# A change to a kernel

A Trainium2 kernel in Tile. Each change is traced through the code before it is run; then its result is given, and at the end why.

## The inputs

From the reference program:

~~~python
D_MODEL = 1024
BATCH = 1
SEQ = 1024
DEPTH = 1
SB_HEADS = 8
SB_HEAD_DIM = 128
SB_WIDTH = SB_HEADS * SB_HEAD_DIM
SB_BLOCK = 128
GDN_HEADS = 8
GDN_HEAD_DIM = 128
GDN_WIDTH = GDN_HEADS * GDN_HEAD_DIM
GDN_CONV = 4
GDN_CHUNK = 64
PEER_HEADS = 8
PEER_N_KEYS = 128
PEER_N_EXPERTS = PEER_N_KEYS * PEER_N_KEYS
PEER_D_KEY = 256
PEER_HALF = PEER_D_KEY // 2
PEER_TOPK = 16
PEER_TOKEN_BLOCK = 128
IN_WIDTH = 3 * SB_WIDTH + 3 * GDN_WIDTH + GDN_WIDTH + 2 * GDN_HEADS + 2 * D_MODEL
EPS = 1e-6
kernel_name = "hybrid_stickbreak_gdn_peer_block"
_drawn_inputs = setup_inputs
def setup_inputs(seed: int = 0) -> dict:
    key = jax.random.key(seed)
    ks = jax.random.split(key, 20)
    f32 = jnp.float32
    nrm = lambda k, shape, scale: jax.random.normal(k, shape, f32) * scale
    gain = lambda k, shape: 1.0 + 0.02 * jax.random.normal(k, shape, f32)
    dt = jnp.exp(jax.random.uniform(ks[7], (DEPTH, GDN_HEADS), f32, np.log(1e-3), np.log(1e-1)))
    return {
        "x": jax.random.normal(ks[0], (BATCH, SEQ, D_MODEL), f32),
        "mix_norm_w": gain(ks[1], (DEPTH, D_MODEL)),
        "w_in": nrm(ks[2], (DEPTH, D_MODEL, IN_WIDTH), D_MODEL ** -0.5),
        "sb_q_norm_w": gain(ks[3], (DEPTH, SB_HEAD_DIM)),
        "sb_k_norm_w": gain(ks[4], (DEPTH, SB_HEAD_DIM)),
        "gdn_conv_w": nrm(ks[5], (DEPTH, GDN_CONV, 3 * GDN_WIDTH), GDN_CONV ** -0.5),
        "gdn_a_log": jnp.log(jax.random.uniform(ks[6], (DEPTH, GDN_HEADS), f32, 1.0, 16.0)),
        "gdn_dt_bias": dt + jnp.log(-jnp.expm1(-dt)),
        "gdn_out_norm_w": gain(ks[8], (DEPTH, GDN_HEAD_DIM)),
        "w_branch_sb": nrm(ks[9], (DEPTH, SB_WIDTH, D_MODEL), SB_WIDTH ** -0.5),
        "w_branch_gdn": nrm(ks[10], (DEPTH, GDN_WIDTH, D_MODEL), GDN_WIDTH ** -0.5),
        "w_out": nrm(ks[11], (DEPTH, D_MODEL, D_MODEL), D_MODEL ** -0.5),
        "ffn_norm_w": gain(ks[12], (DEPTH, D_MODEL)),
        "peer_w_q": nrm(ks[13], (DEPTH, D_MODEL, PEER_HEADS * PEER_D_KEY), D_MODEL ** -0.5),
        "peer_keys1": nrm(ks[14], (DEPTH, PEER_HEADS, PEER_N_KEYS, PEER_HALF), PEER_HALF ** -0.5),
        "peer_keys2": nrm(ks[15], (DEPTH, PEER_HEADS, PEER_N_KEYS, PEER_HALF), PEER_HALF ** -0.5),
        "peer_u": nrm(ks[16], (DEPTH, PEER_N_EXPERTS, D_MODEL), D_MODEL ** -0.5),
        "peer_v": nrm(ks[17], (DEPTH, PEER_N_EXPERTS, D_MODEL), PEER_TOPK ** -0.5),
    }
def setup_inputs(seed=0):
    import zlib
    import numpy as np
    out = dict(_drawn_inputs(seed))
    spreads = {}
    factors = {'mix_norm_w': 2.896,
     'sb_q_norm_w': 7.777,
     'sb_k_norm_w': 7.49,
     'gdn_out_norm_w': 4.96,
     'ffn_norm_w': 24.874}
    for name, (base, spread) in spreads.items():
        noise = np.random.default_rng([zlib.crc32(name.encode()), seed]).standard_normal(out[name].shape)
        drawn = base * np.exp(spread * noise) if base else spread * noise
        out[name] = __import__('jax').numpy.asarray(drawn.astype(out[name].dtype))
    for name, factor in factors.items():
        out[name] = (out[name] * factor).astype(out[name].dtype)
    return out
~~~

## The kernel

This version passes the check below. Parts that the changes do not touch are left out, as marked.

~~~python
from contextlib import ExitStack, contextmanager
import numpy as np
import concourse.bass as bass
import concourse.tile as tile
from concourse import mybir
F32 = mybir.dt.float32
F32R = mybir.dt.float32r
BF16 = mybir.dt.bfloat16
I32 = mybir.dt.int32
U32 = mybir.dt.uint32
AF = mybir.ActivationFunctionType
OP = mybir.AluOpType
AX = mybir.AxisListType
PSUM = bass.MemoryType.PSUM
DRAM = bass.MemoryType.DRAM
P = 128
D = 1024
S = 1024
H = 8
TH = 512
NTB = TH // P
GT = 32
KD = D // P
CB = 256
EPS = 1e-6
PACE = dict(sb=1.1, gdn=1.8, logits=2.5, merge=4.0, out=1.5, route=1.0, table=0, dense=5.0)
NEG = -1e30
C_Q, C_K, C_V = 0, 1024, 2048
C_GQ, C_GK, C_GV, C_GZ = 3072, 4096, 5120, 6144
C_BA = 7168
C_GS, C_GG = 7184, 8208
class Block:
    def __init__(self, tc, ins, out):
        self.tc, self.nc, self.i, self.out, self.tok, self.turn = tc, tc.nc, ins, out, 0, 0
        self.rows, self.due = None, 0.0
    @contextmanager
    def later(self, n):
        self.tc.cur_priority += n
        yield
        self.tc.cur_priority -= n
    def acts(self, ins):
        self.tc.stamp_issue_order_token(ins.ins, f"acttab{self.tok}")
    def back_to_exp(self):
        self.acts(self.nc.scalar.preload_act_table_set("natural_log_exp_and_others"))
        self.tok += 1
    def split(self, hi, lo, src, scale=None):
        nc = self.nc
        if scale is None:
            nc.scalar.copy(hi, src)
            nc.vector.tensor_tensor(lo, src, hi.bitcast(F32), op=OP.subtract)
        else:
            nc.scalar.activation(hi, src, AF.Copy, scale=scale)
            nc.vector.scalar_tensor_tensor(lo, src, scale, hi.bitcast(F32), op0=OP.mult, op1=OP.subtract)
    def mm3(self, out, l, r, first, last):
        mm = self.nc.tensor.matmul
        mm(out, l[0], r[0], start=first, stop=False)
        mm(out, l[0], r[1], start=False, stop=False)
        mm(out, l[1], r[0], start=False, stop=last)
    def rsqrt(self, out, x, pool, n):
        nc = self.nc
        a = pool.tile([P, n], F32, name="rs_a")
        nc.scalar.activation(a, x, AF.Ln)
        nc.scalar.activation(a, a, AF.Exp, scale=-0.5)
        b = pool.tile([P, n], F32, name="rs_b")
        nc.vector.tensor_tensor(b, a, a, op=OP.mult)
        nc.vector.tensor_tensor(b, b, x, op=OP.mult)
        nc.vector.tensor_scalar(b, b, -0.5, 1.5, op0=OP.mult, op1=OP.add)
        nc.vector.tensor_tensor(out, a, b, op=OP.mult)
    def load_w(self, src, c0, n=CB):
        hi = self.wp.tile([P, KD, n], F32R, name="w_hi")
        lo = self.wp.tile([P, KD, n], F32R, name="w_lo")
        for k0 in range(0, KD, 4):
            raw = self.wraw.tile([P, 4, n], F32, name="w_raw")
            self.nc.sync.dma_start(raw, src[k0 * P:(k0 + 4) * P, c0:c0 + n].rearrange("(k p) n -> p k n", p=P))
            for k in range(k0, k0 + 4, 2):
                self.split(hi[:, k:k + 2], lo[:, k:k + 2], raw[:, k - k0:k - k0 + 2])
        return hi, lo
    def pzt(self, shape):
        self.turn ^= 1
        return self.pz.tile(shape, F32, name=f"pz{self.turn}")
    def proj_T(self, out, w, x, j):
        for k in range(KD):
            self.mm3(out, [a[:, k, j * P:(j + 1) * P] for a in w], [a[:, k] for a in x], k == 0, k == KD - 1)
    def proj_N(self, out, w, x, tb):
        for k in range(KD):
            self.mm3(out, [a[:, k, tb * P:(tb + 1) * P] for a in x], [a[:, k] for a in w], k == 0, k == KD - 1)
    def consts(self, cp, cg, cm, tp):
        nc, i = self.nc, self.i
        jp = tp.tile([P, P], I32, name="jp")
        nc.gpsimd.iota(jp, pattern=[[1, P]], base=0, channel_multiplier=-1)
        self.ident = cp.tile([P, P], F32, name="ident")
        nc.vector.tensor_scalar(self.ident, jp, 0.0, None, op0=OP.is_equal)
        self.identr = cm.tile([P, P], F32R, name="identr")
        nc.vector.tensor_scalar(self.identr, jp, 0.0, None, op0=OP.is_equal)
        self.strict = cm.tile([P, P], BF16, name="strict")
        nc.vector.tensor_scalar(self.strict, jp, 0.0, None, op0=OP.is_gt)
        self.tri_incl = cm.tile([P, P], F32, name="tri_incl")
        nc.vector.tensor_scalar(self.tri_incl, jp, 0.0, None, op0=OP.is_ge)
        self.neg_excl = cm.tile([P, P], BF16, name="neg_excl")
        nc.vector.tensor_scalar(self.neg_excl, jp, 0.0, NEG, op0=OP.is_lt, op1=OP.mult)
        self.negr_strict = cm.tile([P, P], F32R, name="negr_strict")
        nc.vector.tensor_scalar(self.negr_strict, jp, 0.0, NEG, op0=OP.is_le, op1=OP.mult)
        self.ntri = cm.tile([P, P], F32R, name="ntri")
        nc.vector.tensor_scalar(self.ntri, jp, 0.0, -1.0, op0=OP.is_le, op1=OP.mult)
        self.nones = cm.tile([P, P], F32R, name="nones")
        nc.vector.tensor_scalar(self.nones, jp, 1000.0, -1.0, op0=OP.is_le, op1=OP.mult)
        self.ones = cm.tile([P, P], F32, name="ones")
        nc.vector.memset(self.ones, 1.0)
        pp = tp.tile([P, P], I32, name="pp")
        nc.gpsimd.iota(pp, pattern=[[0, P]], base=0, channel_multiplier=1)
        jj = tp.tile([P, P], I32, name="jj")
        nc.gpsimd.iota(jj, pattern=[[1, P]], base=0, channel_multiplier=0)
        pq = tp.tile([P, 1], I32, name="pq")
        nc.vector.tensor_copy(pq, pp[:, 0:1])
        jj0 = tp.tile([P, P], I32, name="jj0")
# ... lines 116 to 118 left out
        for l in range(7):
            m = cm.tile([P, P], BF16, name=f"lev{l}")
            nc.vector.tensor_single_scalar(jj, pp, l, op=OP.logical_shift_right)
            nc.vector.tensor_scalar(m, jj, 1.0, -1.0, op0=OP.is_equal, op1=OP.mult)
            nc.vector.tensor_tensor(m, m, self.strict, op=OP.mult)
            self.lev.append(m)
        def col(name, src, n):
            t = cm.tile([P, n], F32, name=name)
            nc.sync.dma_start(t, src)
            return t
        self.qw = col("qw", i["sb_q_norm_w"].rearrange("o p -> p o"), 1)
        nc.vector.tensor_scalar(self.qw, self.qw, float(P) ** -0.5, None, op0=OP.mult)
        self.kw = col("kw", i["sb_k_norm_w"].rearrange("o p -> p o"), 1)
        self.gow = col("gow", i["gdn_out_norm_w"].rearrange("o p -> p o"), 1)
        self.convw = cm.tile([P, 4, 24], F32, name="convw")
        for t in range(4):
            nc.sync.dma_start(self.convw[:, t], i["gdn_conv_w"][0, t].rearrange("(k p) -> p k", p=P))
        self.dtb = cm.tile([P, H], F32, name="dtb")
        nc.sync.dma_start(self.dtb, i["gdn_dt_bias"].to_broadcast([P, H]))
        self.nega = cm.tile([P, H], F32, name="nega")
        nc.sync.dma_start(self.nega, i["gdn_a_log"].to_broadcast([P, H]))
        nc.scalar.activation(self.nega, self.nega, AF.Exp)
        nc.vector.tensor_scalar(self.nega, self.nega, -1.0, None, op0=OP.mult)
        it = tp.tile([P, 16], I32, name="it16")
        nc.gpsimd.iota(it, pattern=[[1, 16]], base=0, channel_multiplier=0)
        self.iota16 = cp.tile([P, 16], F32, name="iota16")
        nc.vector.tensor_copy(self.iota16, it)
        rows = tp.tile([P, 4], F32, name="rows")
        pf = tp.tile([P, 1], F32, name="pf")
# ... lines 148 to 151 left out
        pm = tp.tile([P, 1], I32, name="pm")
        nc.vector.tensor_single_scalar(pm, pq, 31, op=OP.bitwise_and)
        nc.vector.tensor_copy(pf, pm)
        it3 = tp.tile([P, GT], I32, name="it32")
        nc.gpsimd.iota(it3, pattern=[[1, GT]], base=0, channel_multiplier=0)
        self.sel = cg.tile([P, GT], F32, name="sel")
        nc.vector.tensor_copy(self.sel, it3)
        nc.vector.tensor_scalar(self.sel, self.sel, pf, None, op0=OP.is_equal)
        jc = tp.tile([P, P], F32, name="jc")
        nc.vector.tensor_scalar(jc, jj0, -64.0, None, op0=OP.add)
        self.selv = cg.tile([P, P], F32, name="selv")
# ... lines 163 to 166 left out
        it2 = tp.tile([P, P], I32, name="it128")
        nc.gpsimd.iota(it2, pattern=[[1, P]], base=0, channel_multiplier=0)
        self.iota128 = cp.tile([P, P], F32, name="iota128")
        nc.vector.tensor_copy(self.iota128, it2)
        self.ef = {b: [cg.tile([P, P], F32, name=f"ef{b}_{t}") for t in range(2)] for b in self.dense_blks}
        self.gate = [(cg if b in self.ef else cp).tile([P, P], F32, name=f"gate{b}") for b in range(S // P)]
        self.expert = {b: cp.tile([P, P], I32, name=f"expert{b}") for b in range(S // P) if b not in self.ef}
        self.state = cm.tile([P, H, P], F32, name="state")
        nc.vector.memset(self.state, 0.0)
        self.halo = cm.tile([P, 24, 3], F32, name="halo")
        nc.vector.memset(self.halo, 0.0)
    def norm_in(self, half, hx, pool):
        nc = self.nc
        wrow = pool.tile([P, D], F32, name="mixw")
        nc.sync.dma_start(wrow, self.i["mix_norm_w"].to_broadcast([P, D]))
        for tb in range(NTB):
            t0 = half * TH + tb * P
            x = pool.tile([P, D], F32, name="xin", bufs=2)
            nc.sync.dma_start(x, self.i["x"][0, t0:t0 + P, :])
            self.norm_T(hx, x, wrow, tb, pool)
    def sb_qk(self, hx, pair, col):
        nc, pool = self.nc, self.pj
        w = self.load_w(self.i["w_in"][0], col + pair * CB)
        ss = pool.tile([P, NTB, 2], F32, name="qk_ss")
        junk = pool.tile([P, P], F32, name="qk_junk", bufs=1)
        nat = pool.tile([P, 2, NTB, P], F32, name="pj")
        for tb in range(NTB):
            if tb % 2 == 0:
                ps2 = self.pmm.tile([P, 2, 2, P], F32, name="mm")
# ... lines 196 to 203 left out
        r = pool.tile([P, NTB, 2], F32, name="qk_r")
        self.rsqrt(r.rearrange("p a b -> p (a b)"), ssf, pool, NTB * 2)
        for tb in range(NTB):
            for h in range(2):
                nc.scalar.activation(nat[:, h, tb], nat[:, h, tb], AF.Copy, scale=r[:, tb, h:h + 1])
        return nat
    def sb_qk_T(self, nat, wcol, o):
        nc = self.nc
        for h in range(2):
            ps = self.pmm.tile([P, NTB, P], F32, name="mm")
            for tb in range(NTB):
                nc.tensor.transpose(ps[:, tb], nat[:, h, tb], self.ident)
            nc.scalar.activation(o[:, h], ps.rearrange("p a b -> p (a b)"), AF.Copy, scale=wcol)
    def sb_v(self, hx, pair, v):
        w = self.load_w(self.i["w_in"][0], C_V + pair * CB)
        for tb in range(NTB):
            if tb % 2 == 0:
                ps2 = self.pmm.tile([P, 2, CB], F32, name="mm")
            self.proj_N(ps2[:, tb % 2], w, hx, tb)
            if tb % 2 == 1:
                self.nc.scalar.copy(v[:, tb - 1:tb + 1], ps2)
    def sb_attend(self, half, head, q, kts, vs):
        nc, pool, mm = self.nc, self.ch, self.nc.tensor.matmul
        nb = len(kts)
        po = self.pc.tile([P, TH], F32, name="pc")
        pc = self.pc.tile([P, TH], F32, name="pc")
        for j in reversed(range(nb)):
# ... lines 231 to 235 left out
            pz = self.pzt([P, TH])
            mm(pz[:, c0:], kts[j], q[:, c0:], start=True, stop=True)
            t = pool.tile([P, TH], F32, name="sb_t", bufs=3)
            nc.scalar.activation(t[:, c0:], pz[:, c0:], AF.Abs)
            nc.scalar.activation(t[:, c0:], t[:, c0:], AF.Exp, scale=-1.0)
            nc.scalar.activation(t[:, c0:], t[:, c0:], AF.Ln, bias=1.0)
            nc.vector.scalar_tensor_tensor(t[:, c0:], pz[:, c0:], 0.0, t[:, c0:], op0=OP.max, op1=OP.add)
            if diag:
                nc.vector.tensor_tensor(t[:, c0:d1], t[:, c0:d1], self.strict, op=OP.mult)
            hi = pool.tile([P, TH], F32R, name="sb_hi", bufs=3)
            lo = pool.tile([P, TH], F32R, name="sb_lo", bufs=3)
# ... lines 247 to 251 left out
            a = pool.tile([P, TH], F32, name="sb_a", bufs=3)
# ... lines 253 to 263 left out
        o = pool.tile([P, TH], F32, name="sb_a", bufs=3)
        nc.scalar.copy(o, po)
        nc.sync.dma_start(self.o_sb[half][head], o)
    def sb_proj(self, half, hx, pair):
        nc = self.nc
        B = self.qkv.tile([P, 8, TH], F32, name="qkv")
# ... lines 270 to 280 left out
    def sb_pair(self, half, pair, kqv):
        nc = self.nc
        k, q, v = kqv
        for h in range(2):
            kts = [k[:, h, j * P:(j + 1) * P] for j in range(NTB)]
            vs = [v[:, j, h * P:(h + 1) * P] for j in range(NTB)]
            if half:
                ko = self.ch.tile([P, TH], F32, name="ko", bufs=2)
                nc.sync.dma_start(ko, self.k_old[pair][:, h])
                vo = self.ch.tile([P, NTB, P], F32, name="vo", bufs=2)
# ... lines 291 to 294 left out
    def mixers(self, half, hx):
        tp = lambda name, bufs: self.tc.tile_pool(name=name, bufs=bufs, reuse_waits="tile")
        with self.tc.tile_pool(name="pj", bufs=2, side="right", reuse_waits="tile") as self.pj, tp("qkv", 2) as self.qkv, \
                tp("gg", 1) as gg:
            nxt = self.sb_proj(half, hx, 0)
            with tp("sc", 2) as self.ch:
                for pair in range(H // 2):
                    cur = nxt
                    with self.later(2000):
                        if pair < H // 2 - 1:
                            nxt = self.sb_proj(half, hx, pair + 1)
                        else:
                            G = self.gdn_gates(half, hx, gg)
                            nxt = self.gdn_proj(half, hx, 0)
                    self.sb_pair(half, pair, cur)
            with tp("gc", 2) as self.ch:
                for pair in range(H // 2):
                    cur = nxt
# ... lines 313 to 319 left out
    def gdn_gates(self, half, hx, pool):
# ... lines 321 to 323 left out
        ps = self.pmm.tile([P, TH], F32, name="mm")[0:16]
        for k in range(KD):
            self.mm3(ps, [a[:, k] for a in w], [a[:, k] for a in hx], k == 0, k == KD - 1)
        bT = self.pj.tile([P, 2 * TH], F32, name="pj")[0:16, 0:TH]
        nc.scalar.copy(bT, ps)
        ps = self.pmm.tile([P, NTB, 16], F32, name="mm")
        for tb in range(NTB):
            nc.tensor.transpose(ps[:, tb], bT[:, tb * P:(tb + 1) * P], self.ident[0:16, 0:16])
        t = lambda nm: pool.tile([P, NTB, H], F32, name=nm)
        f = lambda a: a.rearrange("p a b -> p (a b)")
        a, e, beta, g = t("g_a"), t("g_e"), t("g_beta"), t("g_g")
        nc.scalar.activation(beta, ps[:, :, 0:H], AF.Exp, scale=-1.0)
        nc.vector.tensor_scalar(beta, beta, 1.0, None, op0=OP.add)
        nc.vector.reciprocal(beta, beta)
        nc.vector.tensor_tensor(a, ps[:, :, H:16], self.dtb[:, None, :].to_broadcast([P, NTB, H]), op=OP.add)
        nc.scalar.activation(e, a, AF.Abs)
        nc.scalar.activation(e, e, AF.Exp, scale=-1.0)
        nc.scalar.activation(e, e, AF.Ln, bias=1.0)
        nc.vector.scalar_tensor_tensor(a, a, 0.0, e, op0=OP.max, op1=OP.add)
        nc.vector.tensor_tensor(g, a, self.nega[:, None, :].to_broadcast([P, NTB, H]), op=OP.mult)
        ps2 = self.pmm.tile([P, 2, n], F32, name="mm")
        nc.tensor.matmul(ps2[:, 0], self.tri_incl, f(g), start=True, stop=True)
        nc.tensor.matmul(ps2[:, 1], self.ones, f(g), start=True, stop=True)
        G = {"beta": beta}
        G["gc"], G["ngc"], G["wk"], G["eg"], G["egl"] = t("gc"), t("ngc"), t("wk"), t("eg"), t("egl")
        nc.vector.tensor_copy(f(G["gc"]), ps2[:, 0])
        nc.vector.tensor_scalar(f(G["ngc"]), ps2[:, 0], -1.0, None, op0=OP.mult)
        nc.vector.tensor_tensor(f(G["wk"]), ps2[:, 1], f(G["gc"]), op=OP.subtract)
        nc.scalar.activation(f(G["wk"]), f(G["wk"]), AF.Exp)
        nc.scalar.activation(f(G["eg"]), f(G["gc"]), AF.Exp)
        nc.scalar.activation(f(G["egl"]), ps2[:, 1], AF.Exp)
        G["neg_eg"] = t("neg_eg")
        nc.vector.tensor_scalar(f(G["neg_eg"]), f(G["eg"]), -1.0, None, op0=OP.mult)
        return G
    def gdn_proj(self, half, hx, pair):
        nc, pool = self.nc, self.pj
        B = self.qkv.tile([P, 8, TH], F32, name="qkv")
        for n, col in enumerate((C_GQ, C_GK, C_GV, C_GZ)):
            w = self.load_w(self.i["w_in"][0], col + pair * CB)
            for h in range(2):
                ps = self.pmm.tile([P, TH], F32, name="mm")
# ... lines 365 to 368 left out
                else:
                    blk = n * H + pair * 2 + h
                    x = pool.tile([P, 2 * TH], F32, name="pj")[:, 0:3 + TH]
# ... lines 372 to 374 left out
                    cw = lambda t: self.convw[:, t, blk:blk + 1]
                    nc.scalar.activation(y, ps, AF.Copy, scale=cw(3))
                    for t in range(3):
                        nc.vector.scalar_tensor_tensor(y, x[:, t:t + TH], cw(t), y, op0=OP.mult, op1=OP.add)
# ... lines 379 to 381 left out
    def gdn_head(self, half, head, G, r):
        nc, pool, mm = self.nc, self.ch, self.nc.tensor.matmul
        qT, kT, vT, sz = r["q"], r["k"], r["v"], r["z"]
        f = lambda a: a.rearrange("p a b -> p (a b)")
        tb_sl = lambda a, c: a[:, c * P:(c + 1) * P]
        col = lambda nm, c: G[nm][:, c, head:head + 1]
        W = lambda nm, **kw: pool.tile([P, NTB, P], F32, name=nm, **kw)
        pg = lambda: self.pz.tile([P, NTB, P], F32, name=f"pz{head % 2}")
        pn = pg()
        pn2 = f(pn)[:, 0:8]
        for a, src in enumerate((qT, kT)):
            sq = W("g_TN").rearrange("p a b -> p (a b)")
            nc.scalar.activation(sq, src, AF.Square)
            for c in range(NTB):
                mm(pn2[:, a * 4 + c:a * 4 + c + 1], tb_sl(sq, c), self.ones[:, 0:1], start=True, stop=True)
        T = lambda nm: pool.tile([P, NTB], F32, name=nm)
        nrm = pool.tile([P, 8], F32, name="g_nrm")
        nc.vector.tensor_scalar(nrm, pn2, EPS, None, op0=OP.add)
        tq, tk = nrm[:, 0:4], nrm[:, 4:8]
        rk, rho, r2, br2, brr = T("g_rk"), T("g_rho"), T("g_r2"), T("g_br2"), None
        self.rsqrt(rk, tk, pool, NTB)
        nc.vector.tensor_tensor(rho, rk, tk, op=OP.mult)
        nc.vector.reciprocal(r2, tk)
        nc.vector.tensor_tensor(br2, r2, G["beta"][:, :, head], op=OP.mult)
        px = pg()
        for c in range(NTB):
            mm(px[:, c], col("gc", c).to_broadcast([P, P]), self.ident, start=True, stop=True)
        dec = W("g_dec")
        nc.vector.tensor_tensor(dec, px, self.neg_excl[:, None, :].to_broadcast([P, NTB, P]), op=OP.add)
        for c in range(NTB):
            nc.scalar.activation(dec[:, c], dec[:, c], AF.Exp, bias=col("ngc", c))
        pk = pg()
        for c in range(NTB):
            mm(pk[:, c], tb_sl(kT, c), tb_sl(kT, c), start=True, stop=True)
        MT = W("g_MT")
        for c in range(NTB):
            nc.vector.scalar_tensor_tensor(MT[:, c], pk[:, c], br2[:, c:c + 1], dec[:, c], op0=OP.mult, op1=OP.mult)
        M = W("g_M")
        p3 = pg()
        for c in range(NTB):
            nc.tensor.transpose(p3[:, c], MT[:, c], self.ident)
        nc.scalar.copy(M, p3)
        lev = lambda l: self.lev[l][:, None, :].to_broadcast([P, NTB, P])
        X, TT = MT, W("g_TT")
        nc.vector.tensor_tensor(X, MT, lev(0), op=OP.mult)
        nc.vector.tensor_tensor(TT, X, self.ident[:, None, :].to_broadcast([P, NTB, P]), op=OP.add)
        TN = W("g_TN")
        X = X[:, 0:2].rearrange("p c d -> p (c d)").rearrange("p (c d) -> p c d", c=NTB)
        for l in range(1, 7):
# ... lines 431 to 434 left out
            for c in range(NTB):
                nc.tensor.transpose(p4[:, c], TT[:, c], self.ident)
            nc.scalar.copy(TN, p4)
            p5 = pg()[:, 0:2].rearrange("p c d -> p (c d)").rearrange("p (c d) -> p c d", c=NTB)
            for c in range(NTB):
                mm(p5[:, c], M[:, c], odd(TT[:, c]), start=True, stop=True)
            n = lev.shape[1]
            r4 = lambda a: a.rearrange("p c (b s) -> p c b s", s=1 << l)
            nc.vector.tensor_tensor(r4(X), r4(p5), lev[:, None].to_broadcast([P, NTB, n, 1 << l]), op=OP.mult)
            p6 = pg()[:, 0:2].rearrange("p c d -> p (c d)").rearrange("p (c d) -> p c d", c=NTB)
            for c in range(NTB):
                mm(p6[:, c], TN[:, c], X[:, c], start=True, stop=True)
            to = odd(f(TT))
            nc.vector.tensor_tensor(to, cmp(p6), to, op=OP.add)
            self.gather("gdn")
        pq = pg()
        for c in range(NTB):
            mm(pq[:, c], tb_sl(kT, c), tb_sl(qT, c), start=True, stop=True)
        at = W("g_at", bufs=1)
        nc.vector.tensor_tensor(at, pq, dec, op=OP.mult)
        kn, vn = W("g_kn", bufs=1), W("g_vn", bufs=1)
        p1 = pg()
        for c in range(NTB):
            nc.tensor.transpose(p1[:, c], tb_sl(kT, c), self.ident)
        for c in range(NTB):
            nc.scalar.activation(kn[:, c], p1[:, c], AF.Copy, scale=col("wk", c))
        p2 = pg()
        for c in range(NTB):
            nc.tensor.transpose(p2[:, c], tb_sl(vT, c), self.ident)
        for c in range(NTB):
            nc.scalar.activation(vn[:, c], p2[:, c], AF.Copy, scale=rho[:, c:c + 1])
        St = self.state[:, head]
        o = dec
        for c in range(NTB):
            ps = self.pc.tile([P, 2, P], F32, name="pc")
            mm(ps[:, 0], tb_sl(kT, c), St, start=True, stop=True)
            mm(ps[:, 1], tb_sl(qT, c), St, start=True, stop=True)
            R = pool.tile([P, P], F32, name="g_R")
            nc.vector.scalar_tensor_tensor(R, ps[:, 0], col("neg_eg", c), vn[:, c], op0=OP.mult, op1=OP.add)
            o1 = pool.tile([P, P], F32, name="g_o1")
            nc.scalar.activation(o1, ps[:, 1], AF.Copy, scale=col("eg", c))
            ps = self.pc.tile([P, P], F32, name="pc")
            mm(ps, TT[:, c], R, start=True, stop=True)
            u = pool.tile([P, P], F32, name="g_u")
            nc.scalar.activation(u, ps, AF.Copy, scale=br2[:, c:c + 1])
            ps = self.pc.tile([P, 2, P], F32, name="pc")
            mm(ps[:, 0], kn[:, c], u, start=True, stop=True)
            mm(ps[:, 1], at[:, c], u, start=True, stop=True)
            nc.vector.scalar_tensor_tensor(St, St, col("egl", c), ps[:, 0], op0=OP.mult, op1=OP.add)
            nc.vector.tensor_tensor(o[:, c], ps[:, 1], o1, op=OP.add)
            self.gather("gdn")
        m = T("g_m")
        jk = pool.tile([P, P], F32, name="g_o1")
        for c in range(NTB):
            nc.scalar.activation(jk, o[:, c], AF.Square, accum_out=m[:, c:c + 1])
        t2, fr = T("g_t2"), T("g_fr")
        nc.vector.tensor_scalar(t2, tq, EPS * P, None, op0=OP.mult)
        nc.vector.scalar_tensor_tensor(t2, m, 1.0 / P, t2, op0=OP.mult, op1=OP.add)
        self.rsqrt(fr, t2, pool, NTB)
        nc.vector.tensor_tensor(o, o, fr[:, :, None].to_broadcast([P, NTB, P]), op=OP.mult)
        p7 = pg()
        for c in range(NTB):
            nc.tensor.transpose(p7[:, c], o[:, c], self.ident)
        ot = sz
        nc.vector.scalar_tensor_tensor(ot, f(p7), self.gow, sz, op0=OP.mult, op1=OP.mult)
        nc.sync.dma_start(self.o_gdn[half][head], ot)
    def gate_logits(self, half, hx):
        nc = self.nc
        for br, gcol in enumerate((C_GS, C_GG)):
            for c in range(D // CB):
                w = self.load_w(self.i["w_in"][0], gcol + c * CB)
                for j in range(2):
                    ps = self.pmm.tile([P, TH], F32, name="mm")
                    self.proj_T(ps, w, hx, j)
                    y = self.pj.tile([P, 2 * TH], F32, name="pj")[:, 0:TH]
                    nc.scalar.copy(y, ps)
                    nc.sync.dma_start(self.gl_d[half][br][c * 2 + j], y)
                    self.gather("logits")
    def merge(self, half, mg, pool):
        nc = self.nc
        part = pool.tile([P, KD, TH], F32, name="part")
        for br, (osrc, wname) in enumerate(((self.o_sb, "w_branch_sb"), (self.o_gdn, "w_branch_gdn"))):
            o = [pool.tile([P, KD, TH], F32R, name=f"o{a}") for a in range(2)]
            for h in range(H):
                raw = pool.tile([P, TH], F32, name="o_raw", bufs=3)
                nc.sync.dma_start(raw, osrc[half][h])
                self.split(o[0][:, h], o[1][:, h], raw)
            for c in range(D // CB):
                wb = self.load_w(self.i[wname][0], c * CB)
                for j in range(2):
                    k = c * 2 + j
                    th = pool.tile([P, TH], F32, name="th", bufs=4)
                    nc.sync.dma_start(th, self.gl_d[half][br][k])
                    self.acts(nc.scalar.activation(th, th, AF.Sigmoid))
                    pb = self.pmm.tile([P, TH], F32, name="mm")
# ... lines 530 to 532 left out
                    else:
                        nc.vector.tensor_tensor(th, pb, th, op=OP.mult)
                        nc.vector.tensor_tensor(th, th, part[:, k], op=OP.add)
                        self.split(mg[0][:, k], mg[1][:, k], th)
                    self.gather("merge")
            self.back_to_exp()
    def out_proj(self, half, mg, x2):
# ... lines 540 to 543 left out
        for c in range(D // CB):
            w = self.load_w(self.i["w_out"][0], c * CB)
            for tb in range(NTB):
                if tb % 2 == 0:
                    ps2 = self.pmm.tile([P, 2, CB], F32, name="mm")
# ... lines 549 to 552 left out
    def keys_T(self, kp):
        nc = self.nc
        kt = kp.tile([P, H, 2, P], F32, name="kt")
        for t, nm in enumerate(("peer_keys1", "peer_keys2")):
            raw = kp.tile([P, H, P], F32, name="kraw", bufs=2)
            nc.sync.dma_start(raw, self.i[nm][0].rearrange("h n d -> n h d"))
            for h0 in range(0, H, 4):
                ps = self.pzt([P, 4, P])
                for h in range(4):
                    nc.tensor.transpose(ps[:, h], raw[:, h0 + h], self.ident)
                nc.scalar.copy(kt[:, h0:h0 + 4, t], ps)
        nc.sync.dma_start(self.keys_d, kt)
    def ffn_norm(self, half, x2, hx, pool):
        nc = self.nc
        wrow = pool.tile([P, D], F32, name="ffnw")
        nc.sync.dma_start(wrow, self.i["ffn_norm_w"].to_broadcast([P, D]))
        for tb in range(NTB):
            h2 = self.norm_T(hx, x2[:, tb], wrow, tb, pool)
            nc.sync.dma_start(self.h2_d[half * NTB + tb], h2)
            nc.sync.dma_start(self.x2_d[half * NTB + tb], x2[:, tb])
            if half * NTB + tb in self.hd_d:
                for a in range(2):
                    nc.sync.dma_start(self.hd_d[tb][a], hx[a][:, :, tb * P:(tb + 1) * P].bitcast(F32))
    def norm_T(self, hx, x, wrow, tb, pool):
        nc = self.nc
        h = pool.tile([P, D], F32, name="n_h", bufs=2)
        ss = pool.tile([P, 1], F32, name="n_ss", bufs=2)
        nc.scalar.activation(h, x, AF.Square, accum_out=ss)
        nc.vector.tensor_scalar(ss, ss, 1.0 / D, EPS, op0=OP.mult, op1=OP.add)
        r = pool.tile([P, 1], F32, name="n_r", bufs=2)
        self.rsqrt(r, ss, pool, 1)
        nc.vector.scalar_tensor_tensor(h, x, r, wrow, op0=OP.mult, op1=OP.mult)
        for k0 in range(0, KD, 4):
            ps = self.pzt([P, 4, P])
            for k in range(4):
                nc.tensor.transpose(ps[:, k], h[:, (k0 + k) * P:(k0 + k + 1) * P], self.ident)
            self.split(*[a[:, k0:k0 + 4, tb * P:(tb + 1) * P] for a in hx], ps)
        return h
    def top16(self, v, ix, s):
        nc = self.nc
        nc.vector.max(v[:, 0:8], s)
        nc.vector.max_index(ix[:, 0:8], v[:, 0:8], s)
        nc.vector.match_replace(s, v[:, 0:8], s, -3.0e38)
        nc.vector.max(v[:, 8:16], s)
        nc.vector.max_index(ix[:, 8:16], v[:, 8:16], s)
    def route(self, half, hx, pool):
        nc, mm = self.nc, self.nc.tensor.matmul
        K = 16
        v = [self.rb.tile([P, 2, H, K], F32, name="r_v", bufs=4) for _ in range(NTB)]
        ix = [self.rb.tile([P, 2, H, K], U32, name="r_ix", bufs=4) for _ in range(NTB)]
        for h in range(H):
            w = self.load_w(self.i["peer_w_q"][0], h * CB)
            q = []
            for t in range(2):
                ps = self.pmm.tile([P, TH], F32, name="mm")
                self.proj_T(ps, w, hx, t)
                qt = pool.tile([P, TH], F32, name="r_q", bufs=3)
                nc.scalar.copy(qt, ps)
                q.append(qt)
            for tb in range(0, NTB, 2):
                ps = self.pzt([P, 2, 2, P])
                for u in range(2):
                    for t in range(2):
                        mm(ps[:, u, t], q[t][:, (tb + u) * P:(tb + u + 1) * P], self.keysT[:, h, t],
                           start=True, stop=True)
                s = pool.tile([P, 2, 2, P], F32, name="r_s", bufs=2)
                nc.scalar.copy(s, ps)
# ... lines 620 to 624 left out
    def route_block(self, half, tb, v, ix):
        nc = self.nc
        K = 16
# ... lines 628 to 630 left out
        cand = pool.tile([P, H, P], F32, name="r_scr")[:, :, 0:112]
        nc.vector.tensor_tensor(cand[:, :, 0:64].rearrange("p h (i j) -> p h i j", j=16),
                                v[:, 0, :, 0:4, None].to_broadcast([P, H, 4, 16]),
                                v[:, 1, :, None, :].to_broadcast([P, H, 4, 16]), op=OP.add)
        nc.vector.tensor_tensor(cand[:, :, 64:112].rearrange("p h (i j) -> p h i j", j=4),
                                v[:, 0, :, 4:16, None].to_broadcast([P, H, 12, 4]),
                                v[:, 1, :, None, 0:4].to_broadcast([P, H, 12, 4]), op=OP.add)
        cv = pool.tile(B3, F32, name="r_cv")
        c = pool.tile(B3, U32, name="r_c")
# ... lines 640 to 644 left out
        gs = pool.tile([P, H], F32, name="r_gs")
# ... lines 646 to 648 left out
        T = lambda nm, dt=F32: pool.tile(B3, dt, name=nm)
# ... lines 650 to 657 left out
        tab = pool.tile([P, 2, H, K], F32, name="r_tab")
        nc.vector.scalar_tensor_tensor(tab.rearrange("p t h k -> p (t h) k"), ix.rearrange("p t h k -> p (t h) k"),
                                       1.0 / 256, self.iota16[:, None, :].to_broadcast([P, 2 * H, K]),
                                       op0=OP.mult, op1=OP.add)
        HH = H // 2
        B4 = [P, HH, K, K]
        e = []
        for t in range(2):
            et = T(f"r_f{'ab'[t]}")
            for h0 in (0, HH):
                hs = slice(h0, h0 + HH)
                oh = pool.tile([P, D], F32, name="r_scr").rearrange("p (h k j) -> p h k j", h=HH, k=K)
                nc.vector.tensor_tensor(oh, tab[:, t, hs, None, :].to_broadcast(B4),
                                        fi[t][:, hs, :, None].to_broadcast(B4), op=OP.subtract)
                nc.vector.tensor_reduce(et[:, hs], oh, axis=AX.X, op=OP.min, apply_absolute_value=True)
            e.append(et)
        if blk in self.ef:
            for t in range(2):
# ... lines 676 to 680 left out
    def gate_consts(self, pool):
        nc = self.nc
        self.R = pool.tile([P, GT, P], F32R, name="gt_R")
        nc.vector.tensor_tensor(self.R, self.sel[:, :, None].to_broadcast([P, GT, P]),
                                self.selv[:, None, :].to_broadcast([P, GT, P]), op=OP.mult)
        self.L = [pool.tile([P, P], F32R, name=f"gt_L{a}") for a in range(2)]
        for L in self.L:
            nc.vector.tensor_scalar(L, self.iota128, 0.0, 1.0, op0=OP.mult, op1=OP.add)
    def gate_table(self, n, blk, pool):
        nc, mm = self.nc, self.nc.tensor.matmul
        ps = self.pzt([P, 2, P])
        for a, src in enumerate((self.ef[blk][0], self.gate[blk])):
            nc.tensor.transpose(ps[:, a], src, self.ident)
        tr = pool.tile([P, 3, P], F32, name="gt_tr", bufs=2)
        nc.scalar.copy(tr[:, 0:2], ps)
        nc.vector.tensor_scalar(tr[:, 2], tr[:, 1], -1.0, None, op0=OP.mult)
        er = pool.tile([P, 2, P], F32R, name="gt_er", bufs=2)
        nc.vector.tensor_scalar(er[:, 0], self.ef[blk][1], -64.0, None, op0=OP.add)
        nc.vector.tensor_tensor(er[:, 1], er[:, 0].bitcast(F32), er[:, 0].bitcast(F32), op=OP.mult)
        R = 8
        for c in range(P // GT):
            L = self.L[c % 2]
            for a in range(2):
                nc.sync.dma_start(L[a * GT:(a + 1) * GT].bitcast(F32), er[c * GT:(c + 1) * GT, a].bitcast(F32))
            stg = pool.tile([P, P, GT], F32, name="gt_stg", bufs=2)
            for t0 in range(0, GT, R):
                t1 = c * GT + t0
                B = [P, R, P]
                o1 = pool.tile(B, F32, name="gt_o1", bufs=3)
                nc.vector.tensor_tensor(o1, self.iota128[:, None, :].to_broadcast(B),
                                        tr[:, 0, t1:t1 + R, None].to_broadcast(B), op=OP.is_equal)
                o2 = pool.tile(B, F32, name="gt_o2", bufs=3)
                gated = t1 // R % 2 == 0
                for u0 in range(0, R, 4):
                    pd = self.pz.tile([P, 4, P], F32, name="pz1")
                    mm(pd, L[0:3 * GT], self.R[0:3 * GT, t0 + u0:t0 + u0 + 4], start=True, stop=True)
                    if gated:
                        for u in range(4):
                            t = t1 + u0 + u
                            nc.scalar.activation(o2[:, u0 + u], pd[:, u], AF.Relu, scale=tr[:, 2, t:t + 1],
                                                 bias=tr[:, 1, t:t + 1])
                    else:
                        nc.scalar.activation(o2[:, u0:u0 + 4], pd, AF.Relu, scale=-1.0, bias=1.0)
                if not gated:
                    nc.vector.tensor_tensor(o1, o1, tr[:, 1, t1:t1 + R, None].to_broadcast(B), op=OP.mult)
                for u0 in range(0, R, 4):
                    pg = self.pc.tile([P, 4, P], F32, name="pc")
                    for u in range(u0, u0 + 4):
                        mm(pg[:, u - u0], o2[:, u], o1[:, u], start=True, stop=True)
                    nc.scalar.copy(stg[:, :, t0 + u0:t0 + u0 + 4], pg.rearrange("p t e -> p e t"))
                self.gather("table")
            nc.sync.dma_start(self.g_d[(n * P + c * GT) // GT], stg)
    def dense(self, hx, blks, G, routes, gctx):
        nc, mm = self.nc, self.nc.tensor.matmul
        nb = len(blks)
        W = nb * P
        x0 = TH - W
        NE1 = P
        GQ = 4
        LEAD, SL, PRE, NA, AB, VB, GB = 6, 0, 8, 8, 10, 6, 1
        U, V = self.i["peer_u"][0], self.i["peer_v"][0]
        with ExitStack() as ctx:
            pool = lambda *a, **k: ctx.enter_context(self.tc.tile_pool(*a, reuse_waits="tile", **k))
            up = pool(name="up", bufs=2)
            def prep(e1):
                raw = up.tile([P, D], F32, name="u_raw")
                nc.sync.dma_start(raw, U[e1 * P:(e1 + 1) * P, :])
                ut = [up.tile([P, KD, P], F32R, name=f"ut{a}") for a in range(2)]
                for k0 in range(0, KD, 4):
                    ps = self.pz.tile([P, 4, P], F32, name="pz0")
                    for k in range(4):
                        nc.tensor.transpose(ps[:, k], raw[:, (k0 + k) * P:(k0 + k + 1) * P], self.ident)
                    self.split(ut[0][:, k0:k0 + 4], ut[1][:, k0:k0 + 4], ps)
                return ut
            uts, acts, A, gts, Vs = [prep(0)], [], [], [], []
            def scores():
                e1 = len(acts)
                if e1 + 1 < NE1:
                    uts.append(prep(e1 + 1))
                ut = uts[e1]
                ps = self.pmm.tile([P, W], F32, name="mm")
                for k in range(KD):
                    for a in range(2):
                        mm(ps, ut[0][:, k], hx[a][:, k, x0:], start=k + a == 0, stop=False)
                for k in range(KD):
                    mm(ps, ut[1][:, k], hx[0][:, k, x0:], start=False, stop=k == KD - 1)
                act = up.tile([P, W], F32, name="u_act", bufs=NA)
                nc.scalar.activation(act, ps, AF.Gelu)
                acts.append(act)
            def weigh(vp):
                e1 = len(A)
                act = acts[e1]
                if e1 % GQ == 0:
                    gts.append(vp.tile([P, W // GT, GQ, GT], F32, name="d_g", bufs=GB))
# ... lines 775 to 779 left out
                nc.vector.tensor_tensor(a3, a3, gts[-1][:, :, e1 % GQ], op=OP.mult)
                a2 = [vp.tile([P, W], F32R, name=f"d_a{a}", bufs=AB) for a in range(2)]
                self.split(a2[0], a2[1], act)
                A.append(a2)
            def values(vp):
                k = len(Vs)
                e1, dh = k // (2 * G) * G + k % G, k // G % 2
                raw = up.tile([P, 2, 512], F32, name="v_raw")
                nc.sync.dma_start(raw, V[e1 * P:(e1 + 2) * P, dh * 512:dh * 512 + 512].rearrange("(q p) d -> p q d", p=P))
                v2 = [vp.tile([P, 2, 512], F32R, name=f"d_v{a}", bufs=VB // 2) for a in range(2)]
                self.split(v2[0], v2[1], raw)
                Vs.extend([[a[:, q] for a in v2] for q in range(2)])
            for n, blk in enumerate(b for b in blks if b < NTB):
                for a in range(2):
                    nc.sync.dma_start(hx[a][:, :, x0 + n * P:x0 + (n + 1) * P].bitcast(F32), self.hd_d[blk][a])
            with self.tc.tile_pool(name="gt", bufs=1, reuse_waits="tile") as gt:
                self.gate_consts(gt)
                for n, blk in enumerate(blks):
                    if blk >= NTB:
                        routes[blk - NTB]()
                    self.gate_table(n, blk, gt)
# ... lines 801 to 806 left out
            gctx.close()
            vp = pool(name="vp", bufs=2)
            acc = vp.tile([P, nb, D], F32, name="d_acc", bufs=1)
            gp2 = pool(name="gp2", bufs=1)
            self.row_bufs += [(gp2, f"gb_row{4 + k}") for k in range(2)]
            for k in range(0, VB, 2):
                values(vp)
            for k in range(LEAD):
                weigh(vp)
            for k in range(2 * NE1):
                g, dh, q = k // (2 * G), k // G % 2, k % G
                if q == 0:
                    ps = [self.pc.tile([P, 512], F32, name="pc") if n % 2 else self.pz.tile([P, 512], F32, name="pz1")
                          for n in range(nb)]
                for n in range(nb):
                    self.mm3(ps[n], [a[:, n * P:(n + 1) * P] for a in A[g * G + q]], Vs[k], q == 0, q == G - 1)
                    if q == G - 1:
                        sl = slice(dh * 512, dh * 512 + 512)
# ... lines 825 to 828 left out
                if k % 2 == 1:
                    if len(acts) < min(NE1, k // 2 + 1 + LEAD + SL):
                        scores()
                    if len(A) < NE1:
                        weigh(vp)
                    self.gather("dense")
                    if len(Vs) < 2 * NE1:
                        values(vp)
            del self.row_bufs[4:]
            for n, blk in enumerate(blks):
                nc.sync.dma_start(self.out[0, blk * P:(blk + 1) * P, :], acc[:, n])
    def gather_rows(self, blks):
# ... lines 841 to 844 left out
        for blk in blks:
            h2 = self.gp.tile([P, D], F32, name="gb_h2", bufs=1)
            nc.sync.dma_start(h2, self.h2_d[blk])
            act = self.gp.tile([P, n], F32, name="gb_act")
            ix = self.expert[blk]
            acc = None
            for p in range(2 * n):
                if p == n:
# ... lines 853 to 855 left out
                    acc = self.gp.tile([P, D], F32, name="gb_h2", bufs=1)
# ... lines 857 to 859 left out
                r = pool.tile([P, D], F32, name=name, bufs=1)
# ... lines 861 to 867 left out
                if self.anchor is not None:
                    self.tc.add_manual_dep(i.ins, self.anchor.name, mybir.DependencyInfo(
# ... lines 870 to 888 left out
    def half(self, half, hx, new_h, st, x2_in):
        nc, tc = self.nc, self.tc
        tp = lambda name, **k: tc.tile_pool(name=name, bufs=1, reuse_waits="tile", **k)
# ... lines 892 to 897 left out
        with tp("rt") as rt:
            with tp("fn") as fn:
                x2 = fn.tile([P, NTB, D], F32, name="x2")
                self.keysT = rt.tile([P, H, 2, P], F32, name="keysT")
# ... lines 902 to 906 left out
                hf = [hb.tile([P, KD, TH], F32R, name=f"hf{a}") for a in range(2)]
# ... lines 908 to 915 left out
def block_kernel(tc, ins, out, x2_in=None, dense_blks=(2, 3, 6, 7), G=8):
# ... lines 917 to 919 left out
    with ExitStack() as ctx:
        pool = lambda *a, **k: ctx.enter_context(tc.tile_pool(*a, **k))
        b.acts(nc.scalar.preload_act_table_set("natural_log_exp_and_others"))
        dr = pool(name="dram", bufs=1, space=DRAM)
        b.o_sb = [[dr.tile([P, TH], F32, name=f"osb{a}_{h}") for h in range(H)] for a in range(2)]
        b.o_gdn = [[dr.tile([P, TH], F32, name=f"ogd{a}_{h}") for h in range(H)] for a in range(2)]
        b.k_old = [dr.tile([P, 2, TH], F32, name=f"kold{h}") for h in range(H // 2)]
        b.v_old = [dr.tile([P, NTB, CB], F32, name=f"vold{h}") for h in range(H // 2)]
        b.gl_d = [[[dr.tile([P, TH], F32, name=f"gl{a}{c}_{h}") for h in range(KD)] for c in range(2)] for a in range(2)]
        b.hd_d = {n: [dr.tile([P, KD, P], F32, name=f"hd{n}_{a}") for a in range(2)] for n in b.dense_blks if n < NTB}
        b.g_d = dr.tile([len(b.dense_blks) * P // GT, P, P, GT], F32, name="g_d")
        b.h2_d = [dr.tile([P, D], F32, name=f"h2d{a}") for a in range(S // P)]
        b.x2_d = [dr.tile([P, D], F32, name=f"x2d{a}") for a in range(S // P)]
        b.keys_d = dr.tile([P, H, 2, P], F32, name="keys_d")
# ... lines 934 to 939 left out
        cg = gctx.enter_context(tc.tile_pool(name="cg", bufs=1, side="right"))
        b.rb = gctx.enter_context(tc.tile_pool(name="rb", bufs=1, side="right"))
        with ExitStack() as rctx:
            right = lambda name, bufs: rctx.enter_context(tc.tile_pool(name=name, bufs=bufs, side="right"))
# ... lines 944 to 947 left out
            new_h = lambda: [hp.tile([P, KD, TH], F32R, name=f"h{a}") for a in range(2)]
            with tc.tile_pool(name="ctmp", bufs=1) as tp:
# ... lines 950 to 965 left out
_INS = ("x", "mix_norm_w", "w_in", "sb_q_norm_w", "sb_k_norm_w", "gdn_conv_w", "gdn_a_log", "gdn_dt_bias",
        "gdn_out_norm_w", "w_branch_sb", "w_branch_gdn", "w_out", "ffn_norm_w", "peer_w_q", "peer_keys1",
        "peer_keys2", "peer_u", "peer_v")
def kernel(**inputs):
# ... lines 970 to 973 left out
    for name in _INS:
        a = np.ascontiguousarray(inputs[name])
        arrays[name] = a
        ins[name] = nc.dram_tensor(name, a.shape, mybir.dt.from_np(a.dtype), kind="ExternalInput").ap()
    out = nc.dram_tensor("out", (1, S, D), F32, kind="ExternalOutput").ap()
# ... lines 979 to 982 left out
~~~

## The check

Each version is built for the chip and then run in the instruction-level simulator with its race detector on. The run must end, and the outputs must be finite and agree with the reference within bounds. A version can fail by a data race, a semaphore race, a deadlock, NaN or inf, wrong values, a read of memory that it has not written, or a refusal by the build. The simulator fills memory that was never written with NaN and refuses most reads of bytes that still belong to an earlier tile. Tile gives a tile its slot at its first write; tiles of one tag take their slots in the order in which the code first writes them, while other ready work may be reordered; a deadlock over slots is found when the kernel is built.

## Change 1, to the kernel above

~~~diff
--- before.py
+++ after.py
@@ -96,8 +96,9 @@
         nc.vector.tensor_scalar(self.strict, jp, 0.0, None, op0=OP.is_gt)
         self.tri_incl = cm.tile([P, P], F32, name="tri_incl")
         nc.vector.tensor_scalar(self.tri_incl, jp, 0.0, None, op0=OP.is_ge)
-        self.neg_excl = cm.tile([P, P], BF16, name="neg_excl")
-        nc.vector.tensor_scalar(self.neg_excl, jp, 0.0, NEG, op0=OP.is_lt, op1=OP.mult)
+        self.negr_excl = cm.tile([P, NTB, P], F32R, name="negr_excl")
+        for c in range(NTB):
+            nc.vector.tensor_scalar(self.negr_excl[:, c], jp, 0.0, NEG, op0=OP.is_lt, op1=OP.mult)
         self.negr_strict = cm.tile([P, P], F32R, name="negr_strict")
         nc.vector.tensor_scalar(self.negr_strict, jp, 0.0, NEG, op0=OP.is_le, op1=OP.mult)
         self.ntri = cm.tile([P, P], F32R, name="ntri")
@@ -404,12 +405,13 @@
         nc.vector.reciprocal(r2, tk)
         nc.vector.tensor_tensor(br2, r2, G["beta"][:, :, head], op=OP.mult)
         px = pg()
-        for c in range(NTB):
-            mm(px[:, c], col("gc", c).to_broadcast([P, P]), self.ident, start=True, stop=True)
+        mm(f(px), self.identr, f(self.negr_excl), start=True, stop=True)
+        for c in range(NTB):
+            mm(px[:, c], col("gc", c).to_broadcast([P, P]), self.ident, start=False, stop=True,
+               skip_group_check=True)
         dec = W("g_dec")
-        nc.vector.tensor_tensor(dec, px, self.neg_excl[:, None, :].to_broadcast([P, NTB, P]), op=OP.add)
-        for c in range(NTB):
-            nc.scalar.activation(dec[:, c], dec[:, c], AF.Exp, bias=col("ngc", c))
+        for c in range(NTB):
+            nc.scalar.activation(dec[:, c], px[:, c], AF.Exp, bias=col("ngc", c))
         pk = pg()
         for c in range(NTB):
             mm(pk[:, c], tb_sl(kT, c), tb_sl(kT, c), start=True, stop=True)
@@ -491,7 +493,8 @@
         nc.vector.tensor_scalar(t2, tq, EPS * P, None, op0=OP.mult)
         nc.vector.scalar_tensor_tensor(t2, m, 1.0 / P, t2, op0=OP.mult, op1=OP.add)
         self.rsqrt(fr, t2, pool, NTB)
-        nc.vector.tensor_tensor(o, o, fr[:, :, None].to_broadcast([P, NTB, P]), op=OP.mult)
+        for c in range(NTB):
+            nc.scalar.activation(o[:, c], o[:, c], AF.Copy, scale=fr[:, c:c + 1])
         p7 = pg()
         for c in range(NTB):
             nc.tensor.transpose(p7[:, c], o[:, c], self.ident)
@@ -786,9 +789,10 @@
                 e1, dh = k // (2 * G) * G + k % G, k // G % 2
                 raw = up.tile([P, 2, 512], F32, name="v_raw")
                 nc.sync.dma_start(raw, V[e1 * P:(e1 + 2) * P, dh * 512:dh * 512 + 512].rearrange("(q p) d -> p q d", p=P))
-                v2 = [vp.tile([P, 2, 512], F32R, name=f"d_v{a}", bufs=VB // 2) for a in range(2)]
-                self.split(v2[0], v2[1], raw)
-                Vs.extend([[a[:, q] for a in v2] for q in range(2)])
+                for q in range(2):
+                    v2 = [vp.tile([P, 512], F32R, name=f"d_v{a}", bufs=VB) for a in range(2)]
+                    self.split(v2[0], v2[1], raw[:, q])
+                    Vs.append(v2)
             for n, blk in enumerate(b for b in blks if b < NTB):
                 for a in range(2):
                     nc.sync.dma_start(hx[a][:, :, x0 + n * P:x0 + (n + 1) * P].bitcast(F32), self.hd_d[blk][a])
~~~

### Trace

1. The hunks in order.
 - consts: `neg_excl` (BF16, [P, P], 256 bytes per partition) becomes `negr_excl` (F32R, [P, NTB, P], 2048 bytes) in pool `cm`, filled by four VectorE writes.
 - gdn_head, `px`: one F32R matmul now writes the mask over all 512 columns with `start=True`. Four fp32 matmuls follow with `start=False`, and ScalarE reads `px` directly into `dec`.
 - gdn_head, output norm: one VectorE multiply becomes four ScalarE copies scaled by `fr`.
 - dense, `values`: tags `d_v0` and `d_v1` go from three slots of [P, 2, 512] to six of [P, 512].

2. Mask contents. `jp` comes from `pattern=[[1, P]], base=0, channel_multiplier=-1`, so `jp[p, j] = j - p`. For each c, `tensor_scalar(self.negr_excl[:, c], jp, 0.0, NEG, op0=OP.is_lt, op1=OP.mult)` writes NEG where j < p and 0 elsewhere. The old tile used the same expression. For c = 0, 2 and 3 the slices start at bytes 0, 1024 and 1536, and the four cover all 2048 bytes. Is the int32 input with F32R output a new operand form? `self.negr_strict` is produced the same way, with the same types. The tile is fully written before any read of it, and `jp` lies in the temporary pool while all four reads are traced inside consts.

3. Does a stale `neg_excl` remain? In the printed code its only reader was the removed `tensor_tensor` line. Parts of other methods are left out, so an unseen reader cannot be excluded; none is visible.

4. Operands of the mask matmul: `mm(f(px), self.identr, f(self.negr_excl), start=True, stop=True)`. `identr` is F32R [P, P], the identity. `f` merges the last two dimensions, so `px` [P, 4, P] becomes [P, 512], and so does the mask. The output is 512 fp32 values, 2048 bytes, exactly one PSUM bank; the moving operand is 128 by 512. Both limits in the Trainium skill's TensorE page are met with equality. Both operands are F32R, in SBUF, and start at partition 0. The result is `identr.T @ negr_excl`: for row p only k = p contributes, so columns with j < p hold about -1e30 and the rest hold 0. The other products are 0 times a finite -1e30, which is 0, so no NaN arises. F32R rounding of -1e30 leaves a huge finite negative number, well inside fp32 range.

5. Do the accumulating matmuls add or overwrite? The Trainium skill's PSUM page says a matmul with the first flag clears the bits over the whole bank for the quadrants it writes and sets them for the elements it writes; a later one without the flag adds where the bit is set. Here all 128 partitions and all 512 columns are set by the mask matmul. Then c = 0 writes columns 0..127, c = 2 columns 256..383 and c = 3 columns 384..511, each with `start=False`. All land on set bits and add. No later `start=True` touches this bank before the read: the next one is for `pk`, which is another `pg()` tile. Matmuls start and complete in program order on TensorE, by the same skill, so the mask is down before the adds.

6. Was the old loop's `start=True` needed per column group? Keeping it would have cleared the bank's bits but not the data; each now uses False and the mask survives. Mixed dtypes in one accumulation (F32R first, fp32 after) both end as fp32 in PSUM. The `stop` flag on the first one has no hardware effect; the group check is addressed by `skip_group_check=True`. Whether another printed line passes that argument: none does. sb_attend's mask lines are left out, so its acceptance by the builder rests on nothing printed, and a refusal is not shown either.

7. Values in `px`: `col("gc", c).to_broadcast([P, P])` as stationary gives lhsT[k, m] = gc[k], and times identity gives out[m, n] = gc[n]. Unmasked: 0 + gc[n], exactly the old number. Masked: about -1e30 + gc[n], which stays about -1e30. The old path added the mask on VectorE afterwards; addition commutes here.

8. `nc.scalar.activation(dec[:, c], px[:, c], AF.Exp, bias=col("ngc", c))` computes exp(px - gc[m]). Masked gives exp(about -1e30) = 0; the ScalarE page describes exp's far negative side as about 0, and the old code fed the same magnitude. ScalarE may read PSUM at fp32. The bias is [P, 1] from G["ngc"], unchanged. `dec` is first written here by slices c = 0..3, all of [P, 4, P] before MT reads `dec[:, c]`. The four PE writes to `px` precede the ScalarE reads by data dependency, which Tile turns into semaphores; the bank is shared by c = 1's matmul and c = 0's read, and same-bank pairs of two engines inside a tensor are serialized. No collision follows.

9. Slots of `pz`: `pg()` alternates nothing within a head; tag `pz{head % 2}`. Sequence pn, px, pk, p3 is unchanged in number and order. `px` is released after the fourth activation. The next tile's writer waits on ScalarE rather than VectorE; ScalarE's activations need only px, ngc and the free `g_dec` slot, none of which needs pk. No cycle is formed.

10. Output norm: `nc.scalar.activation(o[:, c], o[:, c], AF.Copy, scale=fr[:, c:c + 1])`. `fr` is [P, 4] from rsqrt, so the column is [P, 1], one scale per token row; the old broadcast `fr[:, :, None]` gave the same factor to block c. Input and output are the same fp32 range exactly, elementwise. All four run before the transposes of `o[:, c]` read them. Copy with a pointer scale already appears for `kn` with `col("wk", c)`. The earlier Square reads of `o` come first on the same engine and feed `m`, hence `fr`.

11. `values`, bytes: formerly 3 × 4096 per tag, now 6 × 2048, equal at 12288. First call: k = 0, e1 = 0, dh = 0, raw holds rows 0..255; q = 0 and 1 give Vs[0] and Vs[1], as before. k is taken before the appends. With k = 8: e1 = 0, dh = 1. Last call k = 254: e1 = 15·8 + 6 = 126, dh = 31 % 2 = 1, covering experts 126 and 127. The consumer at k uses g = k // 16 and q = k % 8, matching.

12. Slot cycle: the prologue `range(0, VB, 2)` makes Vs[0..5], filling six slots of each tag. At k = 1, after matmuls on Vs[0] and Vs[1], values makes Vs[6] and Vs[7], which take those two slots. At a middle k = 101, Vs[100] and Vs[101] are already consumed when Vs[106] and Vs[107] are created. Per q, the first writes go hi then lo, and each slot waits only for matmuls issued earlier. `v_raw` is read by both q splits before its slot returns, and those splits wait only on earlier matmuls. Could this deadlock? Nothing earlier needs a later V tile.

13. Types: Vs entries are now lists of whole tiles; mm3 passes `r[0]` as the moving operand, as `self.ident` is passed whole elsewhere. `split` calls `hi.bitcast(F32)` on a whole tile, as the old code did.

14. Space: `cm` grows by 2048 - 256 = 1792 bytes per partition. The pool openings and several tiles are partly left out, so the total cannot be formed; this remains the main uncertainty.

15. Weighing: no ordering, value or initialization fault followed from any step. The riskiest access is the `start=False` accumulation into `px`, closed by `mm(f(px), self.identr, f(self.negr_excl), start=True, stop=True)` covering the whole bank. What remains is a refusal for space or for the keyword, neither shown. The forecast is that the version passes.

Verdict before the run: it passes the check (chance of passing: 83 in 100).

### Result

The version passed the check.

## Why change 1 passed

A near version produced NaN or inf:

~~~text
NonfiniteError: dt.float32@pz0_3658_set:[[512, 128], [1, 128]]_acted has 5460 nonfinite elements, 33.3251953125%
~~~

From that version to this one:

~~~diff
--- before.py
+++ after.py
@@ -406,7 +406,8 @@
         nc.vector.tensor_tensor(br2, r2, G["beta"][:, :, head], op=OP.mult)
         px = pg()
-        for c in range(NTB):
-            mm(px[:, c], col("gc", c).to_broadcast([P, P]), self.ident, start=True, stop=True)
-        mm(f(px), self.identr, f(self.negr_excl), start=False, stop=True, skip_group_check=True)
+        mm(f(px), self.identr, f(self.negr_excl), start=True, stop=True)
+        for c in range(NTB):
+            mm(px[:, c], col("gc", c).to_broadcast([P, P]), self.ident, start=False, stop=True,
+               skip_group_check=True)
         dec = W("g_dec")
         for c in range(NTB):
~~~

The place most likely to break is the order and flags of the five matmuls into one PSUM bank. The deciding rule is the Trainium skill's PSUM page: a start matmul clears the bits, not the data, of the whole 2 KiB bank on the quadrants it writes; a later matmul adds where the bit is set and overwrites where it is clear. `mm(f(px), self.identr, f(self.negr_excl), start=True, stop=True)` comes first and sets all 512 columns, so each `start=False` `gc` matmul adds.

The near version ran four `start=True` matmuls first. Each cleared the bits of the earlier blocks, so only columns 384 to 511 were set when the mask came with `start=False`; columns 0 to 383 were overwritten by the mask and lost `gc`. `AF.Exp, bias=col("ngc", c)` then computed exp(-gc[p]) where j >= p, and `gc` is negative, since `nega` is.

The message fits: 128 by 128 is 16384, and 5460 is 33.325 per cent of it. 5460 = 104·105/2, the entries with j >= p in rows 24 to 127, where exp(-gc[p]) overflows. That the named tile is one `px` block being activated is likely; the message does not name the instruction.

On a chip. No chip run of this version is shown, and a pass in the simulator leaves that open.

The trace in hindsight. The forecast held for the right cause: step 5 decided it. Incomplete: step 6, "cleared the bank's bits but not the data": that is true of the clearing, but a start matmul also overwrites its own 128 columns, so the mask there would be lost. False: step 8, "The four PE writes to `px`": with the mask matmul there are five. False: step 11, "covering experts 126 and 127": `V[e1 * P:(e1 + 2) * P` with e1 = 126 gives 256 rows, 16128 to 16383. Step 6 did not work out that four starts before the mask would leave only 128 of 512 columns accumulating. The pass settles step 6's doubt about `skip_group_check` and step 14's about space, both open for lack of printed lines; step 3 rested on left-out lines too.

To carry over. When several matmuls are summed in one PSUM bank, check that no start matmul on the same bank and quadrants comes between a column's first matmul and the last one that adds to it, since each start clears the written bits of the whole bank on its quadrants.
